# A change to a kernel

A Trainium2 kernel in Tile. Each change is traced through the code before it is run; then its result is given, and at the end why.

## The inputs

From the reference program:

~~~python
D_MODEL = 1024
BATCH = 1
SEQ = 256
DEPTH = 1
HEAD_DIM = 64
N_HEADS_DSA = 8
N_HEADS_MOBA = 8
N_IDX_HEADS = 4
IDX_DIM = 64
DSA_TOPK = 256
MOBA_BLOCK = 256
MOBA_TOPK = 3
N_BUCKETS = 32
MAX_DISTANCE = 128
D_FF = 2816
Q_BLOCK = 128
MOBA_Q_CHUNK = 32
EPS = 1e-6
W_DSA = N_HEADS_DSA * HEAD_DIM
W_MOBA = N_HEADS_MOBA * HEAD_DIM
W_IDX_Q = N_IDX_HEADS * IDX_DIM
SPLIT_SIZES = (W_DSA, W_DSA, W_DSA, W_MOBA, W_MOBA, W_MOBA, W_IDX_Q, IDX_DIM, N_IDX_HEADS, 2 * D_MODEL)
SPLIT_POINTS = tuple(int(v) for v in np.cumsum(SPLIT_SIZES)[:-1])
D_IN = int(sum(SPLIT_SIZES))
DEPTH_2 = 2
N_MIXERS = 2
N_MLA_LAYERS = (DEPTH_2 + 1) // 2
N_SB_LAYERS = DEPTH_2 // 2
BLOCK_Q = 128
MLA_HEADS = 8
MLA_Q_LORA = 384
MLA_KV_LORA = 256
MLA_NOPE = 128
MLA_ROPE = 64
MLA_V = 128
ROPE_THETA = 10000.0
POS_OFFSET_MAX = 4096
SB_HEADS = 8
SB_HEAD_DIM = D_MODEL // SB_HEADS
MEM_LEN = 256
MEM_HEADS = 4
MEM_HEAD_DIM = 128
D_FF_2 = 4 * D_MODEL
NEG_BIG = -1e30
_drawn_inputs = setup_inputs
def setup_inputs(seed=0):
    out = dict(first_inputs(seed))
    for name, value in second_inputs(seed + 1).items():
        if name != "x":
            out[name + "_2"] = value
    return out
def setup_inputs(seed=0):
    import zlib
    import numpy as np
    out = dict(_drawn_inputs(seed))
    spreads = {}
    factors = {'ffn1_norm': 3.446,
     'mix_norm': 3.247,
     'b_gate': 6.108,
     'q_norm_dsa': 8.0,
     'k_norm_dsa': 8.0,
     'q_norm_moba': 8.0,
     'k_norm_moba': 8.0,
     'ffn2_norm': 6.235,
     'rel_bias': 3.632,
     'norm_mix_2': 4.822,
     'norm_cross_2': 8.0,
     'norm_mem_2': 8.0,
     'norm_final_2': 7.877,
     'mla_g_q_2': 8.0,
     'mla_g_kv_2': 8.0,
     'norm_mlp_2': 8.0}
    for name, (base, spread) in spreads.items():
        noise = np.random.default_rng([zlib.crc32(name.encode()), seed]).standard_normal(out[name].shape)
        drawn = base * np.exp(spread * noise) if base else spread * noise
        out[name] = __import__('jax').numpy.asarray(drawn.astype(out[name].dtype))
    for name, factor in factors.items():
        out[name] = (out[name] * factor).astype(out[name].dtype)
    return out
~~~

## The kernel

This version passes the check below. Parts that the changes do not touch are left out, as marked.

~~~python
import math
from collections import deque
from contextlib import ExitStack
import numpy as np
import concourse.bass as bass
from concourse import mybir
FT = mybir.dt.float32
FR = mybir.dt.float32r
I32 = mybir.dt.int32
AF = mybir.ActivationFunctionType
OP = mybir.AluOpType
AX = mybir.AxisListType
EPS = 1e-6
BIG = -1e38
NEG = -1e30
GONE = -3e38
D = 1024
DFF = 2816
DMLP = 4096
NW = 4
PIECE = 1024
NRAW = 5
WARM = 50
class Arena:
    def __init__(self, tile, elems, slot):
        self.tile = tile
        self.SLOT = slot // 32
        self.n = elems // 32
        self.free_at = [0] * self.n
        self.used = [False] * self.n
        self.clock = 0
        self.live = 0
    def alloc(self, elems):
        n = -(-elems // 32)
        best = None
        for o in range(0, self.n - n + 1, self.SLOT if n >= self.SLOT else 4):
            if any(self.used[o:o + n]):
                continue
            s0 = o // self.SLOT * self.SLOT
            fresh = 0 if n >= self.SLOT else not any(self.used[s0:s0 + self.SLOT])
            key = (fresh, max(self.free_at[o:o + n]))
            if best is None or key < best[:2]:
                best = (*key, o)
        assert best is not None, f"arena is full: {n * 32} wanted, {self.live * 32} of {self.n * 32} live"
        o = best[2]
        for i in range(o, o + n):
            self.used[i] = True
        self.live += n
        return Buf(self, o, n, elems)
class Buf:
    def __init__(self, arena, o, n, elems):
        self.arena, self.o, self.n = arena, o, n
        self.ap = arena.tile[:, o * 32:o * 32 + elems]
    def v(self, pat=None, **kw):
        return self.ap if pat is None else self.ap.rearrange(pat, **kw)
    def free(self):
        a = self.arena
        a.clock += 1
        for i in range(self.o, self.o + self.n):
            a.used[i] = False
            a.free_at[i] = a.clock
        a.live -= self.n
class Banks:
    def __init__(self, tiles):
        self.tiles = tiles
        self.free_list = deque(range(len(tiles)))
    def alloc(self):
        assert self.free_list, "no PSUM bank"
        return Bank(self, self.free_list.popleft())
class Bank:
    def __init__(self, pool, i):
        self.pool, self.i = pool, i
        self.ap = pool.tiles[i]
    def free(self):
        self.pool.free_list.append(self.i)
class Block:
    pass
class Stream:
    def __init__(self, nc, raw, high, low, plan):
        self.nc, self.raw, self.high, self.low = nc, raw, high, low
        self.plan = plan
        self.pieces = [(b, o, src, shape) for b, (_, ps) in enumerate(plan) for (o, src, shape) in ps]
        self.loaded = 0
        self.split_piece = 0
        self.prepared = 0
        self.taken = 0
        self.free_slots = deque(range(NW))
        self.slots = {}
    def load(self, n):
        for _ in range(n):
            self._load()
    def start(self, n):
        for _ in range(n):
            self._prep()
    def _raw(self, j, shape):
        n = int(np.prod(shape))
        ap = self.raw[:, (j % NRAW) * PIECE:(j % NRAW) * PIECE + n]
        if len(shape) == 2:
            ap = ap.rearrange("p (a b) -> p a b", a=shape[0])
        return ap
    def _load(self):
        j = self.loaded
        if j < len(self.pieces):
            _, _, src, shape = self.pieces[j]
            self.nc.sync.dma_start(self._raw(j, shape), src)
            self.loaded += 1
    def _prep(self):
        b = self.prepared
        s = self.free_slots.popleft()
        self.slots[b] = s
        while self.split_piece < len(self.pieces) and self.pieces[self.split_piece][0] == b:
            j = self.split_piece
            _, o, _, shape = self.pieces[j]
            n = int(np.prod(shape))
            r = self._raw(j, (n,))
            h = self.high[:, s * 2048 + o:s * 2048 + o + n]
            lo = self.low[:, s * 2048 + o:s * 2048 + o + n]
            self.nc.scalar.activation(h, r, AF.Copy)
            self.nc.vector.tensor_sub(lo, r, h.bitcast(FT))
            self.split_piece += 1
            self._load()
        self.prepared += 1
    def next(self, key):
        assert self.plan[self.taken][0] == key, (self.plan[self.taken][0], key)
        b = self.taken
        self.taken += 1
        blk = Block()
        s = self.slots.pop(b)
        n = max(o + int(np.prod(sh)) for o, _, sh in self.plan[b][1])
        hi = self.high[:, s * 2048:s * 2048 + n]
        lo = self.low[:, s * 2048:s * 2048 + n]
        blk.h, blk.l = hi, lo
        def view(pat, **kw):
            return hi.rearrange(pat, **kw), lo.rearrange(pat, **kw)
        def done():
            self.free_slots.append(s)
            while self.free_slots and self.prepared < len(self.plan):
                self._prep()
        blk.view, blk.done = view, done
        return blk
def row_view(w, r0, nk, c0, n):
    ncol = w.shape[-1]
    return bass.AP(tensor=w.tensor, offset=w.offset + r0 * ncol + c0, ap=[[ncol, 128], [128 * ncol, nk], [1, n]])
def blk_rows(w, r0, nk, c0, n):
    step = max(1, PIECE // n)
    ps = []
    for k in range(0, nk, step):
        m = min(step, nk - k)
        ps.append((k * n, row_view(w, r0 + k * 128, m, c0, n), (m, n)))
    return ps
def col_blocks(key, w, c0, n, nk=8):
    return [(key, blk_rows(w, k * 128, min(4, nk - k), c0, n)) for k in range(0, nk, 4)]
def make_plan(a):
    plan = []
    def ffn(key, gu, down, n):
        gu, down = gu[0], down[0]
        def U(c):
            for k in (0, 4):
                plan.append((key + "u", [(0, row_view(gu, k * 128, 4, c * 256, 256), (4, 256)),
                                         (1024, row_view(gu, k * 128, 4, DFF + c * 256, 256), (4, 256))]))
        def Dn(c):
            plan.append((key + "d", blk_rows(down, c * 256, 2, 0, 1024)))
        for c in range(n):
            U(c)
            if c >= 2:
                Dn(c - 2)
        Dn(n - 2)
        Dn(n - 1)
    def mlp(key, wi, wo):
        for c in range(9):
            if c < 8:
                plan.extend(col_blocks(key + "u", wi, c * 512, 512))
            if c >= 1:
                for k in (0, 2):
                    plan.append((key + "d", blk_rows(wo, ((c - 1) * 4 + k) * 128, 2, 0, 1024)))
    def rows_out(key, w, nk):
        for k in range(0, nk, 2):
            plan.append((key, blk_rows(w, k * 128, 2, 0, 1024)))
    def cross(key, i):
        plan.extend(col_blocks(key + "q", a["xa_w_q_2"][i], 0, 512))
        if i:
            for c in (0, 256):
                plan.append((key + "k", blk_rows(a["xa_w_kv_2"][i], 0, 8, c, 256)))
        plan.extend(col_blocks(key + "v", a["xa_w_kv_2"][i], 512, 512))
        rows_out(key + "o", a["xa_w_o_2"][i], 4)
# ... lines 186 to 209 left out
    def uq_part(k, h0, nh, c0, n):
        return bass.AP(tensor=uq.tensor, offset=uq.offset + k * 128 * 1536 + h0 * 192 + c0,
                       ap=[[1536, 128], [192, nh], [1, n]])
# ... lines 213 to 230 left out
    def __init__(self, width):
        self.width = width
        self.queue = deque()
        self.active = []
    def add(self, *gens):
        self.queue.extend(gens)
# ... lines 237 to 252 left out
    def drain(self):
        while self.queue or self.active:
            self.step()
def fused_kernel(ctx, tc, a, out):
    nc = tc.nc
    PE, ACT, DVE, POOL = nc.tensor, nc.scalar, nc.vector, nc.gpsimd
    ctx.enter_context(tc.manual_schedule())
    sb = ctx.enter_context(tc.tile_pool(name="sb", bufs=1))
    psp = ctx.enter_context(tc.tile_pool(name="ps", bufs=1, space=bass.MemoryType.PSUM))
    drp = ctx.enter_context(tc.tile_pool(name="dr", bufs=1, space=bass.MemoryType.DRAM))
    raw = sb.tile([128, NRAW * PIECE], FT, name="raw")
    wh = sb.tile([128, NW * 2048], FR, name="wh")
    wl = sb.tile([128, NW * 2048], FR, name="wl")
    hres = sb.tile([128, 2, D], FT, name="hres")
    gain = sb.tile([128, D], FT, name="gain")
    FRN = 12416
    FTN = 14720
    fr_tile = sb.tile([128, FRN], FR, name="fr_tile")
    ft_tile = sb.tile([128, FTN], FT, name="ft_tile")
    fr = Arena(fr_tile, FRN, 2048)
    ft = Arena(ft_tile, FTN, 1024)
    banks = Banks([psp.tile([128, 512], FT, name=f"bank{i}") for i in range(8)])
    identf = sb.tile([128, 128], FT, name="identf")
    identr = sb.tile([128, 128], FR, name="identr")
    mhalf = sb.tile([128, 8], FT, name="mhalf")
    cmask = sb.tile([128, 256], FT, name="cmask")
    tri = sb.tile([128, 128], FT, name="tri")
    mones = sb.tile([128, 128], FT, name="mones")
    smask = sb.tile([128, 128], FR, name="smask")
    hgain = sb.tile([128, 4], FT, name="hgain")
    cq = sb.tile([128, 2, 64], FT, name="cq")
    sq = sb.tile([128, 2, 64], FT, name="sq")
    ck = sb.tile([128, 2, 64], FT, name="ck")
    sk = sb.tile([128, 2, 64], FT, name="sk")
    bvec = drp.tile([16, 512], FT, name="bvec")
    bskew = drp.tile([16, 128 * 385], FT, name="bskew")
    def bcast_row(src, n, off=0):
        return bass.AP(tensor=src.tensor, offset=src.offset + off, ap=[[0, 128], [1, n]])
    W = Stream(nc, raw, wh, wl, make_plan(a))
    nc.sync.dma_start(hres[:, 0, 0:512], a["x"][0, 0:128, 0:512])
    nc.sync.dma_start(hres[:, 0, 512:1024], a["x"][0, 0:128, 512:1024])
    nc.sync.dma_start(gain, bcast_row(a["ffn1_norm"], D))
    W.load(2)
    nc.sync.dma_start(hres[:, 1, :], a["x"][0, 128:256, :])
    W.load(NRAW - 2)
    jp = ft.alloc(128)
    POOL.iota(jp.ap.bitcast(I32), pattern=[[1, 128]], base=0, channel_multiplier=-1)
    DVE.tensor_scalar(identf, jp.ap.bitcast(I32), 0.0, None, op0=OP.is_equal)
    DVE.memset(mhalf, -0.5)
    DVE.tensor_scalar(identr, jp.ap.bitcast(I32), 0.0, None, op0=OP.is_equal)
    def small_loads():
        for i, nm in enumerate(("q_norm_dsa", "k_norm_dsa", "q_norm_moba", "k_norm_moba")):
            g = a[nm]
            for s in range(2):
                POOL.dma_start(hgain[s * 64:(s + 1) * 64, i:i + 1],
                               bass.AP(tensor=g.tensor, offset=g.offset, ap=[[1, 64], [1, 1]]))
        DVE.memset(rb.ap[0:64], NEG)
        POOL.dma_start(rb.ap[0:32], a["rel_bias"])
        POOL.dma_start(oh.ap[0:33], a["onehot"])
        POOL.dma_start(pi.ap.bitcast(I32), bass.AP(tensor=a["positions_2"].tensor, offset=a["positions_2"].offset,
                                                   ap=[[1, 128], [128, 2]]))
        POOL.dma_start(fi.ap, bcast_row(a["inv_freq"], 32))
    rb, oh, pi, fi = ft.alloc(16), ft.alloc(384), ft.alloc(2), ft.alloc(32)
    def late_consts():
        DVE.memset(cmask[:, 0:128], 0.0)
        DVE.tensor_scalar(cmask[:, 128:256], jp.ap.bitcast(I32), 0.0, BIG, op0=OP.is_gt, op1=OP.mult)
        DVE.tensor_scalar(tri, jp.ap.bitcast(I32), 0.0, -1.0, op0=OP.is_le, op1=OP.mult)
        DVE.memset(mones, -1.0)
        DVE.tensor_scalar(smask, jp.ap.bitcast(I32), 0.0, NEG, op0=OP.is_le, op1=OP.mult)
        jp.free()
        for i in (0, 2):
            POOL.tensor_scalar(hgain[:, i:i + 1], hgain[:, i:i + 1], 0.125, None, op0=OP.mult)
        p = banks.alloc()
        PE.matmul(p.ap[0:16, 0:384], rb.ap[0:33], oh.ap[0:33], start=True, stop=True)
        bs = ft.alloc(384)
        ACT.activation(bs.ap[0:16], p.ap[0:16, 0:384], AF.Copy)
        p.free()
        POOL.dma_start(bvec[:, 0:384], bs.ap[0:16])
        POOL.dma_start(bass.AP(tensor=bskew.tensor, offset=bskew.offset, ap=[[128 * 385, 16], [385, 128], [1, 383]]),
                       bass.AP(tensor=bvec.tensor, offset=bvec.offset, ap=[[512, 16], [0, 128], [1, 383]]))
        rb.free()
        oh.free()
# ... lines 335 to 341 left out
        scale = 192.0 ** -0.5
# ... lines 343 to 346 left out
        kk, rr, tr = ft.alloc(64), ft.alloc(64), ft.alloc(64)
# ... lines 348 to 365 left out
        for b in (pi, fi, pf, ang, kk, rr, tr):
            b.free()
    def load_gain(src, off=0):
        POOL.dma_start(gain, bcast_row(src, D, off))
    def mm3(o, ah, al, bh, bl, first, last):
        PE.matmul(o, ah, bh, start=first, stop=False)
        PE.matmul(o, ah, bl, start=False, stop=False)
        PE.matmul(o, al, bh, start=False, stop=last)
    class Pair:
        def __init__(self, nk):
            self.nk = nk
            self.bh, self.bl = fr.alloc(nk * 256), fr.alloc(nk * 256)
            self.h = self.bh.v("p (t k c) -> p t k c", t=2, k=nk)
            self.l = self.bl.v("p (t k c) -> p t k c", t=2, k=nk)
        def st(self, t, k):
            return self.h[:, t, k, :], self.l[:, t, k, :]
        def both(self, k):
            return self.h[:, :, k, :], self.l[:, :, k, :]
        def put(self, t, k0, nk, src):
            h, lo = self.h[:, t, k0:k0 + nk, :], self.l[:, t, k0:k0 + nk, :]
            s = src.rearrange("p (k c) -> p k c", k=nk)
            ACT.activation(h, s, AF.Copy)
            DVE.tensor_sub(lo, s, h.bitcast(FT))
        def free(self):
            self.bh.free()
            self.bl.free()
    class Norm:
        def __init__(self, t, x, dst):
            self.t, self.x, self.dst = t, x, dst
            self.ss = ft.alloc(4)
            self.xn = ft.alloc(D)
        def square(self, n):
            s = slice(n * 512, (n + 1) * 512)
            ACT.activation(self.xn.ap[:, s], self.x[:, s], AF.Square, scale=1.0 / 32,
                           accum_out=self.ss.ap[:, n:n + 1])
        def scale(self):
            s = self.ss.ap
            POOL.tensor_scalar(s[:, 2:3], s[:, 0:1], s[:, 1:2], EPS, op0=OP.add, op1=OP.add)
            POOL.tensor_tensor(s[:, 3:4], s[:, 2:3], mhalf[:, 0:1], op=OP.pow)
            for n in range(2):
                c = slice(n * 512, (n + 1) * 512)
                DVE.scalar_tensor_tensor(self.xn.ap[:, c], self.x[:, c], s[:, 3:4], gain[:, c],
                                         op0=OP.mult, op1=OP.mult)
        def tr(self):
            for n in range(2):
                p = banks.alloc()
                for j in range(4):
                    k = n * 4 + j
                    PE.transpose(p.ap[:, j * 128:(j + 1) * 128], self.xn.ap[:, k * 128:(k + 1) * 128], identf)
                self.dst.put(self.t, n * 4, 4, p.ap)
                p.free()
            self.xn.free()
            self.ss.free()
    class Boundary:
        def __init__(self, factor, next_gain, dst=None):
            self.factor, self.next_gain = factor, next_gain
            self.dst = dst
            self.norms = [None, None]
            self.release = None
        def resid(self, t, n, bank):
            s = slice(n * 512, (n + 1) * 512)
            DVE.scalar_tensor_tensor(hres[:, t, s], bank.ap, self.factor, hres[:, t, s], op0=OP.mult, op1=OP.add)
            bank.free()
        def square(self, t, n):
            if self.norms[t] is None:
                if self.dst is None:
                    self.dst = Pair(8)
                self.norms[t] = Norm(t, hres[:, t, :], self.dst)
            self.norms[t].square(n)
        def scale(self, t):
            self.norms[t].scale()
            if t == 1 and self.next_gain is not None:
                self.next_gain()
        def tr(self, t):
            self.norms[t].tr()
            if t == 1 and self.release:
                self.release()
    def final_rows(blks, lhs, t, n, bank, start, mid=None):
        m = len(blks) * 2
        for i, b in enumerate(blks):
            h, lo = b.view("p (k c) -> p k c", k=2)
            s = slice(n * 512, (n + 1) * 512)
            if mid and i == len(blks) - 1:
                mid()
            for k in range(2):
                ah, al = lhs(t, i, k)
                mm3(bank.ap, ah, al, h[:, k, s], lo[:, k, s], start and i == 0 and k == 0, i * 2 + k == m - 1)
    def finish(run, bd, release):
        for n in range(2):
            bk = run(0, n)
# ... lines 456 to 465 left out
        bd.release = release
    def chunk(key, act, n, bd=None, evac=None, nk=8, width=4, view=None, step=None, fine=False):
        pb = [banks.alloc(), banks.alloc()]
        o = [p.ap[:, 0:n] for p in pb]
        nb = nk // width
        def part(b, t, i):
            h, lo = view(b) if view else b.view("p (k c) -> p k c", k=width)
            for k in range(width):
                ah, al = act.st(t, i * width + k)
                mm3(o[t], ah, al, h[:, k], lo[:, k], i == 0 and k == 0, i == nb - 1 and k == width - 1)
                if fine and k == width // 2 - 1:
                    step()
        if bd is not None:
            bs = [W.next(key) for _ in range(nb)]
            for i, b in enumerate(bs):
                if i == nb - 1:
                    h, lo = view(b) if view else b.view("p (k c) -> p k c", k=width)
                    for k in range(width):
                        if k == (width // 2 if n == 512 else width - 1):
                            bd.tr(1)
                        ah, al = act.st(0, i * width + k)
                        mm3(o[0], ah, al, h[:, k], lo[:, k], i == 0 and k == 0, k == width - 1)
                else:
                    part(b, 0, i)
            evac(0, pb[0])
            for i, b in enumerate(bs):
                part(b, 1, i)
            evac(1, pb[1])
            for b in bs:
                b.done()
        else:
            for i in range(nb):
                b = W.next(key)
                for t in range(2):
                    part(b, t, i)
                    if i == nb - 1:
                        evac(t, pb[t])
                    if step:
                        step()
                b.done()
    def wide(act, bks, groups, blk, i, nb, width=4, step=None):
        for q, (p, half, cols) in enumerate(groups):
            for k in range(width):
                wH, wL = cols(blk, k)
                ah, al = act.both(i * width + k)
                o = p.ap[:, half * 256:(half + 1) * 256]
                PE.matmul(o, wH, ah, start=i == 0 and k == 0 and half == 0, stop=False, skip_group_check=True)
                PE.matmul(o, wH, al, start=False, stop=False, skip_group_check=True)
                PE.matmul(o, wL, ah, start=False, stop=i == nb - 1 and k == width - 1, skip_group_check=True)
            if step and q % 2:
                step()
    def hidden_parts(T, x, k0, nk):
        h = T.h[:, :, k0:k0 + nk, :].rearrange("p t k c -> p k t c")
        lo = T.l[:, :, k0:k0 + nk, :].rearrange("p t k c -> p k t c")
        v = x.ap.rearrange("p (k t c) -> p k t c", k=nk, t=2)
        ACT.activation(h, v, AF.Copy)
        DVE.tensor_sub(lo, v, h.bitcast(FT))
    def ffn(key, act, bd_in, bd_out, next_set, mid=None, beside=None, NC=11):
        acc = {}
        hT = {}
        pend = []
        def step():
            if pend:
                pend.pop(0)()
        def first():
            hid = [None, None]
            def evac(t, p):
                x = hid[t] = ft.alloc(256)
                ACT.activation(x.ap, p.ap[:, 0:256], AF.Silu)
                DVE.tensor_mul(x.ap, x.ap, p.ap[:, 256:512])
                p.free()
            def tr():
                p = banks.alloc()
                T = hT[0] = Pair(2)
                for t in range(2):
                    for k in range(2):
                        PE.transpose(p.ap[:, (t * 2 + k) * 128:(t * 2 + k + 1) * 128],
                                     hid[t].ap[:, k * 128:(k + 1) * 128], identf)
                    hid[t].free()
                ACT.activation(T.bh.ap, p.ap, AF.Copy)
                DVE.tensor_sub(T.bl.ap, p.ap, T.bh.ap.bitcast(FT))
                p.free()
            def view(b):
                return b.view("p (g k c) -> p k g c", g=2, k=4)
            chunk(key + "u", act, 512, bd=bd_in, evac=evac, view=view)
            pend.append(tr)
        def U(c):
            pg, pu = banks.alloc(), banks.alloc()
            def cols(g, j):
                s = slice(j * 128, (j + 1) * 128)
                def f(b, k):
                    h, lo = b.view("p (g k c) -> p g k c", g=2, k=4)
                    return h[:, g, k, s], lo[:, g, k, s]
                return f
            groups = [((pg, pu)[g], j, cols(g, j)) for g in range(2) for j in range(2)]
            bs = []
            for i in range(2):
                b = W.next(key + "u")
                wide(act, None, groups, b, i, 2, step=step)
                if i == 0:
                    b.done()
            x = ft.alloc(512)
            ACT.activation(x.ap, pg.ap, AF.Silu)
            DVE.tensor_mul(x.ap, x.ap, pu.ap)
            pg.free()
            pu.free()
            b.done()
            def parts():
                hT[c] = Pair(2)
                hidden_parts(hT[c], x, 0, 2)
                x.free()
            pend.append(parts)
        def down_part(c, b, t, first):
            h, lo = b.view("p (k c) -> p k c", k=2)
            for k in range(2):
                ah, al = hT[c].st(t, k)
                for n in range(2):
                    s = slice(n * 512, (n + 1) * 512)
                    mm3(acc[t, n].ap, ah, al, h[:, k, s], lo[:, k, s], first and k == 0, False)
        first()
        for t in range(2):
            for n in range(2):
                acc[t, n] = banks.alloc()
        for c in range(1, NC):
            U(c)
            if c == 4 and mid:
                mid()
            if beside and c >= 2:
                next(beside, None)
            if c >= 2:
                b = W.next(key + "d")
                down_part(c - 2, b, 0, c == 2)
                step()
                down_part(c - 2, b, 1, c == 2)
                b.done()
                hT.pop(c - 2).free()
        act.free()
        ACT.preload_act_table_set(next_set)
        bs = [W.next(key + "d"), W.next(key + "d")]
        def run(t, n, mid=None):
            final_rows(bs, lambda t, i, k: hT[NC - 2 + i].st(t, k), t, n, acc[t, n], False, mid)
            return acc[t, n]
        def release():
            for b in bs:
                b.done()
            for c in (NC - 2, NC - 1):
                hT.pop(c).free()
        finish(run, bd_out, release)
    def mlp(key, act, bd_in, bd_out):
        acc = {}
        hT = {}
        pend = []
        def step():
            if pend:
                pend.pop(0)()
        def first():
            hid = [None, None]
            def evac(t, p):
                x = hid[t] = ft.alloc(512)
                ACT.activation(x.ap, p.ap, AF.Relu)
                DVE.tensor_mul(x.ap, x.ap, x.ap)
                p.free()
            def tr(t):
                if 0 not in hT:
                    hT[0] = Pair(4)
                x = hid[t]
                p = banks.alloc()
                for k in range(4):
                    PE.transpose(p.ap[:, k * 128:(k + 1) * 128], x.ap[:, k * 128:(k + 1) * 128], identf)
                x.free()
                hT[0].put(t, 0, 4, p.ap)
                p.free()
            chunk(key + "u", act, 512, bd=bd_in, evac=evac)
            pend.extend([lambda: tr(0), lambda: tr(1)])
        def U(c):
            pb = [banks.alloc(), banks.alloc()]
            def cols(j):
                s = slice(j * 128, (j + 1) * 128)
                def f(b, k):
                    h, lo = b.view("p (k c) -> p k c", k=4)
                    return h[:, k, s], lo[:, k, s]
                return f
            groups = [(pb[j // 2], j % 2, cols(j)) for j in range(4)]
            for i in range(2):
                b = W.next(key + "u")
                wide(act, None, groups, b, i, 2, step=step)
                if i == 0:
                    b.done()
            xs = []
            for p in pb:
                x = ft.alloc(512)
                ACT.activation(x.ap, p.ap, AF.Relu)
                DVE.tensor_mul(x.ap, x.ap, x.ap)
                p.free()
                xs.append(x)
            b.done()
            def parts(j):
                if c not in hT:
                    hT[c] = Pair(4)
                hidden_parts(hT[c], xs[j], j * 2, 2)
                xs[j].free()
            pend.extend([lambda: parts(0), lambda: parts(1)])
        def down_part(c, b, i, t):
            h, lo = b.view("p (k c) -> p k c", k=2)
            for k in range(2):
                ah, al = hT[c].st(t, i * 2 + k)
                for n in range(2):
                    s = slice(n * 512, (n + 1) * 512)
                    mm3(acc[t, n].ap, ah, al, h[:, k, s], lo[:, k, s], c == 0 and i == 0 and k == 0, False)
# ... lines 675 to 688 left out
        bs = [W.next(key + "d"), W.next(key + "d")]
        def run(t, n, mid=None):
            final_rows(bs, lambda t, i, k: hT[7].st(t, i * 2 + k), t, n, acc[t, n], False, mid)
            return acc[t, n]
        def release():
            for b in bs:
                b.done()
            hT.pop(7).free()
        finish(run, bd_out, release)
    def softmax_rows(ps, add, L, nm, c0, n, col):
        DVE.tensor_tensor_reduce(out=L[:, c0:c0 + n], in0=ps[:, c0:c0 + n], in1=add, op0=OP.add, op1=OP.min,
                                 scale=-1.0, scalar=3e38, accum_out=nm[:, col:col + 1])
    def exp_rows(L, nm, c0, n, col):
        ACT.activation(L[:, c0:c0 + n], L[:, c0:c0 + n], AF.Exp, bias=nm[:, col:col + 1], scale=-1.0,
                       accum_out=nm[:, 2 + col:3 + col])
    def causal_finish(S, add0, add1, v_at, put, done_add=lambda: None):
# ... lines 705 to 720 left out
        PT = ft.alloc(384)
# ... lines 722 to 734 left out
        def __init__(self, pair, k, half=None):
            self.pair, self.k = pair, k
            self.rows = slice(0, 128) if half is None else slice(half * 64, half * 64 + 64)
        def __call__(self, o):
            h, lo = self.pair.both(self.k)
            h, lo = h[self.rows], lo[self.rows]
            s = o.ap[self.rows, 0:256].rearrange("p (t c) -> p t c", t=2)
            ACT.activation(h, s, AF.Copy)
            DVE.tensor_sub(lo, s, h.bitcast(FT))
    def mixer(act, bd_in, bd_out):
        heads, chain, norms = Side(6), Side(1), Side(4)
        def step():
            norms.step()
            heads.step()
            chain.step()
# ... lines 750 to 752 left out
        def idx_evac(t, p):
            x = idx[t] = ft.alloc(388)
            ACT.activation(x.ap[:, 0:320], p.ap[:, 0:320], AF.Copy)
            ACT.activation(x.ap[:, 320:384], p.ap[:, 256:320], AF.Copy)
            ACT.activation(x.ap[:, 384:388], p.ap[:, 320:324], AF.Copy)
            p.free()
        def indexer():
# ... lines 760 to 771 left out
            for t in range(2):
                n = 128 * (t + 1)
                acc[t] = ft.alloc(n)
                for s in range(2):
# ... lines 776 to 779 left out
                    R = ft.alloc(2 * n)
# ... lines 781 to 802 left out
            ready.add("msel")
        def qk_evac(dst, tag, col):
            def f(t, p):
                ss, y, junk = ft.alloc(16), ft.alloc(512), ft.alloc(64)
# ... lines 807 to 829 left out
            return f
        def v_evac(dst, tag):
            def f(t, p):
                ACT.activation(dst.ap[:, t * 512:(t + 1) * 512], p.ap, AF.Copy)
                p.free()
                ready.add((tag, "v", t))
            return f
        order = [("b", h) for h in range(8)] + [("a", h) for h in range(8)]
        def load_bias(i):
            if i < 16:
                w, h = order[i]
                bias[i] = ft.alloc(256)
                hb = h + (0 if w == "a" else 8)
                s = bskew[hb:hb + 1, :]
                POOL.dma_start(bias[i].ap, bass.AP(tensor=s.tensor, offset=s.offset + 127, ap=[[384, 128], [1, 256]]))
        def head(i):
# ... lines 846 to 852 left out
            S = banks.alloc()
# ... lines 854 to 857 left out
            B = bias.pop(i)
# ... lines 859 to 862 left out
        g = {}
        def gate_chunk(c, bd=None):
            w, n = c // 2, c % 2
            s = slice(n * 512, (n + 1) * 512)
            if n == 0:
                for t in range(2):
                    g[t, w] = ft.alloc(D)
            def evac(t, p):
                DVE.tensor_add(g[t, w].ap[:, s], p.ap, gain[:, s])
                p.free()
            chunk("g", act, 512, bd=bd, evac=evac, step=step)
        def sigmoid(w):
            for n in range(2):
                for t in range(2):
                    c = slice(n * 512, (n + 1) * 512)
                    ACT.activation(g[t, w].ap[:, c], g[t, w].ap[:, c], AF.Sigmoid)
        gate_chunk(2, bd=bd_in)
# ... lines 880 to 921 left out
        def mix_tr(t, n):
            p = banks.alloc()
            for j in range(4):
                c = n * 512 + j * 128
                PE.transpose(p.ap[:, j * 128:(j + 1) * 128], g[t, 0].ap[:, c:c + 128], identf)
            mT.put(t, n * 4, 4, p.ap)
            p.free()
# ... lines 929 to 942 left out
        def after():
            count[0] += 1
            if count[0] in (2, 4):
                pend.pop(0)()
# ... lines 947 to 949 left out
        pb = [banks.alloc(), banks.alloc()]
        bs = [W.next("wo"), W.next("wo")]
        def part(t, o, i, b):
            h, lo = b.view("p (k c) -> p k c", k=4)
            for k in range(4):
                ah, al = mT.st(t, i * 4 + k)
                mm3(o.ap, ah, al, h[:, k], lo[:, k], i == 0 and k == 0, i == 1 and k == 3)
# ... lines 957 to 968 left out
        bs = [W.next("wo"), W.next("wo")]
        pb = [banks.alloc(), banks.alloc()]
# ... lines 971 to 976 left out
        h, lo = bs[1].view("p (k c) -> p k c", k=4)
# ... lines 978 to 985 left out
        def release():
            bs[0].done()
            bs[1].done()
            mT.free()
        bd_out.release = release
    def rows_finish(key, oT, bd_out, step=None, nk=8):
        acc = {}
        for t in range(2):
# ... lines 994 to 1007 left out
        return acc
    def rows_last(key, oT, acc, bd_out, step=None, nk=8):
        bs = [W.next(key), W.next(key)]
        def run(t, n, mid=None):
            final_rows(bs, lambda t, i, k: oT.st(t, nk - 4 + i * 2 + k), t, n, acc[t, n], nk == 4, mid)
            return acc[t, n]
        def release():
            for b in bs:
                b.done()
            oT.free()
        finish(run, bd_out, release)
    def mla(act, bd_in, bd_out, mem):
# ... lines 1020 to 1027 left out
        def lat_norm(p, n, y, g0):
            ss = ft.alloc(4)
            ACT.activation(y.ap[:, 0:n], p.ap[:, 0:n], AF.Square, accum_out=ss.ap[:, 0:1])
            POOL.tensor_scalar(ss.ap[:, 1:2], ss.ap[:, 0:1], 1.0 / n, EPS, op0=OP.mult, op1=OP.add)
            POOL.tensor_tensor(ss.ap[:, 2:3], ss.ap[:, 1:2], mhalf[:, 0:1], op=OP.pow)
            DVE.scalar_tensor_tensor(y.ap[:, 0:n], p.ap[:, 0:n], ss.ap[:, 2:3], gq.ap[:, g0:g0 + n],
                                     op0=OP.mult, op1=OP.mult)
            ss.free()
        def evac_a(t, p):
# ... lines 1037 to 1045 left out
            p.free()
            def tr():
                q = banks.alloc()
                for j in range(3):
                    PE.transpose(q.ap[:, j * 128:(j + 1) * 128], y.ap[:, j * 128:(j + 1) * 128], identf)
                if t == 0:
                    lat["kv"] = Pair(2)
                lat["kv"].put(t, 0, 2, q.ap[:, 0:256])
                ACT.activation(kpv[:, t, :], q.ap[:, 256:384], AF.Copy)
                q.free()
                y.free()
            pend.append(tr)
        def evac_b(t, p):
            y = ft.alloc(384)
            lat_norm(p, 384, y, 0)
            p.free()
            def tr():
                q = banks.alloc()
                for j in range(3):
                    PE.transpose(q.ap[:, j * 128:(j + 1) * 128], y.ap[:, j * 128:(j + 1) * 128], identf)
                if t == 0:
                    lat["q"] = Pair(3)
                lat["q"].put(t, 0, 3, q.ap[:, 0:384])
                q.free()
                y.free()
# ... lines 1071 to 1073 left out
        def step():
            if pend:
                pend.pop(0)()
# ... lines 1077 to 1106 left out
        def head(h):
            pair, half = divmod(h, 2)
            r = slice(half * 64, half * 64 + 64)
            qp = qpT.ap[r, pair * 256:(pair + 1) * 256]
            S = banks.alloc()
            PE.matmul(S.ap[:, 0:128], qnv[:, h, 0:128], knv[:, h, 0:128], start=True, stop=False,
                      skip_group_check=True)
            PE.matmul(S.ap[:, 128:384], qnv[:, h, 128:256], knv[:, h, :], start=False, stop=False,
                      skip_group_check=True)
            PE.matmul(S.ap[:, 0:128], qp[:, 0:128], kpe.ap[r, 0:128], start=False, stop=True, skip_group_check=True)
            PE.matmul(S.ap[:, 128:384], qp[:, 128:256], kpe.ap[r, :], start=False, stop=True, skip_group_check=True)
            yield from causal_finish(S, cmask[:, 128:256], cmask, lambda s: vv[:, s, h, :], PutO(oT, h))
# ... lines 1119 to 1136 left out
        def rope_tr(t):
            p = banks.alloc()
            for j in range(4):
                PE.transpose(p.ap[:, j * 128:(j + 1) * 128], ys[t].ap[:, j * 128:(j + 1) * 128], identf)
            ACT.activation(qpT.v("p (j t c) -> p j t c", j=4, t=2)[:, :, t, :],
                           p.ap.rearrange("p (j c) -> p j c", j=4), AF.Copy)
            p.free()
            ys[t].free()
# ... lines 1145 to 1172 left out
    mem_rstd = sb.tile([128, 4], FT, name="mem_rstd")
# ... lines 1174 to 1223 left out
    def cross(key, act, bd_in, bd_out, mem):
# ... lines 1225 to 1230 left out
        def evac_q(t, p):
            y = qn[t] = ft.alloc(512)
            ACT.activation(y.ap, p.ap, AF.Copy, scale=128.0 ** -0.5)
            p.free()
        chunk(key + "q", act, 512, bd=bd_in, evac=evac_q)
        act.free()
        def q_tr():
            for t in range(2):
                p = banks.alloc()
                for h in range(4):
                    PE.transpose(p.ap[:, h * 128:(h + 1) * 128], qn[t].ap[:, h * 128:(h + 1) * 128], identf)
                ACT.activation(qv[:, :, t, :], p.ap.rearrange("p (h c) -> p h c", h=4), AF.Copy)
                p.free()
                qn[t].free()
            return
            yield
        side.add(q_tr())
        ready = [False]
        def head(h):
            S = banks.alloc()
# ... lines 1251 to 1268 left out
            PT = ft.alloc(512)
# ... lines 1270 to 1286 left out
        def evac_v(t, p):
            ACT.activation(vv[:, t, :, :], p.ap.rearrange("p (h c) -> p h c", h=4), AF.Copy)
            p.free()
# ... lines 1290 to 1297 left out
    def sb_mixer(act, bd_in, bd_out, mem):
# ... lines 1299 to 1329 left out
        for half in range(2):
            V = ft.alloc(1024)
            vv = V.v("p (t h c) -> p t h c", t=2, h=4)
            frees.append(V)
            def evac_v(t, p):
                ACT.activation(vv[:, t], p.ap.rearrange("p (h c) -> p h c", h=4), AF.Copy)
                p.free()
# ... lines 1337 to 1340 left out
            for j in range(2):
                T = {}
# ... lines 1343 to 1357 left out
                def last(T=T, left=left):
                    left[0] -= 1
                    if not left[0]:
                        T["sq"].free()
                        T["sk"].free()
# ... lines 1363 to 1368 left out
        side.add(mem_prep(1, mem))
        acc = rows_finish("so", oT, bd_out, side.step)
        side.drain()
        for b in frees:
            b.free()
        rows_last("so", oT, acc, bd_out)
    class Last(Boundary):
        def tr(self, t):
            n = self.norms[t]
            if t == 1:
                self.release()
            for c in range(2):
                s = slice(c * 512, (c + 1) * 512)
                nc.sync.dma_start(out[0, t * 128:(t + 1) * 128, s], n.xn.ap[:, s])
            n.xn.free()
            n.ss.free()
        def square(self, t, n):
            if self.norms[t] is None:
                self.norms[t] = Norm(t, hres[:, t, :], None)
            self.norms[t].square(n)
    def gains(src, i=0):
        return lambda: load_gain(src, i * D)
    b0 = Boundary(1.0, gains(a["mix_norm"]))
    warm = banks.alloc()
    for _ in range(WARM):
        PE.transpose(warm.ap[:, 0:128], identf, identf)
    warm.free()
    for t in range(2):
        for n in range(2):
            b0.square(t, n)
        b0.scale(t)
        if t == 0:
            b0.tr(0)
        W.start(1)
    b1 = Boundary(0.5, gains(a["b_gate"], 1))
    small_loads()
    ffn("f1", b0.dst, b0, b1, "sigmoid_and_others", mid=late_consts)
    b2 = Boundary(1.0, gains(a["norm_mix_2"]))
    mixer(b1.dst, b1, b2)
    b3 = Boundary(0.5, gains(a["norm_cross_2"]))
    mem = Memory()
    ffn("f2", b2.dst, b2, b3, "natural_log_exp_and_others", beside=mem_prep(0, mem))
    b4 = Boundary(1.0, gains(a["norm_mlp_2"]))
    mla(b3.dst, b3, b4, mem)
    b5 = Boundary(1.0, gains(a["norm_mix_2"], 1))
    cross("x0", b4.dst, b4, b5, mem)
    b6 = Boundary(1.0, gains(a["norm_cross_2"], 1))
    mlp("m0", b5.dst, b5, b6)
    b7 = Boundary(1.0, gains(a["norm_mlp_2"], 1))
    sb_mixer(b6.dst, b6, b7, mem)
    b8 = Boundary(1.0, gains(a["norm_final_2"]))
    cross("x1", b7.dst, b7, b8, mem)
    b9 = Last(1.0, None)
    mlp("m1", b8.dst, b8, b9)
    b9.tr(1)
_INS = ['x', 'ffn1_norm', 'ffn1_w_gu', 'ffn1_w_down', 'mix_norm', 'w_in', 'b_gate', 'q_norm_dsa', 'k_norm_dsa',
        'q_norm_moba', 'k_norm_moba', 'w_branch_dsa', 'w_branch_moba', 'w_out', 'ffn2_norm', 'ffn2_w_gu',
# ... lines 1426 to 1428 left out
def constants():
    inv = (10000.0 ** (-np.arange(0, 64, 2, dtype=np.float64) / 64)).astype(np.float32)[None, :]
    hot = np.zeros((33, 384), np.float32)
    for j in range(383):
        d = 255 - j
# ... lines 1434 to 1442 left out
def build(arrays):
    import concourse.bacc as bacc
    import concourse.tile as tile
    nc = bacc.Bacc("TRN2", target_bir_lowering=False, num_devices=1)
    a = {k[3:]: nc.dram_tensor(k, v.shape, mybir.dt.from_np(v.dtype), kind="ExternalInput").ap()
         for k, v in arrays.items()}
    out = nc.dram_tensor("out_0", (1, 256, D), FT, kind="ExternalOutput").ap()
    with tile.TileContext(nc) as tc:
        with ExitStack() as ctx:
            fused_kernel(ctx, tc, a, out)
    return nc
def kernel(**inputs):
    from concourse.bass_utils import run_bass_kernel_spmd
    arrays = {"in_" + k: np.ascontiguousarray(inputs[k]) for k in _INS}
    arrays.update({"in_" + k: v for k, v in constants().items()})
    nc = build(arrays)
    r = run_bass_kernel_spmd(nc, [arrays], core_ids=[0])
    return r.results[0]["out_0"]
~~~

## The check

Each version is built for the chip and then run in the instruction-level simulator with its race detector on. The run must end, and the outputs must be finite and agree with the reference within bounds. A version can fail by a data race, a semaphore race, a deadlock, NaN or inf, wrong values, a read of memory that it has not written, or a refusal by the build. The simulator fills memory that was never written with NaN and refuses most reads of bytes that still belong to an earlier tile. Tile gives a tile its slot at its first write; tiles of one tag take their slots in the order in which the code first writes them, while other ready work may be reordered; a deadlock over slots is found when the kernel is built.

## Change 1, to the kernel above

~~~diff
--- before.py
+++ after.py
@@ -20,7 +20,8 @@
 NW = 4
 PIECE = 1024
 NRAW = 5
-WARM = 50
+WARM = 14
+WARM2 = 14
 class Arena:
     def __init__(self, tile, elems, slot):
         self.tile = tile
@@ -89,9 +90,6 @@
     def load(self, n):
         for _ in range(n):
             self._load()
-    def start(self, n):
-        for _ in range(n):
-            self._prep()
     def _raw(self, j, shape):
         n = int(np.prod(shape))
         ap = self.raw[:, (j % NRAW) * PIECE:(j % NRAW) * PIECE + n]
@@ -104,22 +102,26 @@
             _, _, src, shape = self.pieces[j]
             self.nc.sync.dma_start(self._raw(j, shape), src)
             self.loaded += 1
+    def piece(self, engine=None):
+        j = self.split_piece
+        b, o, _, shape = self.pieces[j]
+        if b not in self.slots:
+            self.slots[b] = self.free_slots.popleft()
+        s = self.slots[b]
+        n = int(np.prod(shape))
+        r = self._raw(j, (n,))
+        h = self.high[:, s * 2048 + o:s * 2048 + o + n]
+        lo = self.low[:, s * 2048 + o:s * 2048 + o + n]
+        self.nc.scalar.activation(h, r, AF.Copy)
+        (engine or self.nc.vector).tensor_sub(lo, r, h.bitcast(FT))
+        self.split_piece += 1
+        self._load()
+        if self.split_piece == len(self.pieces) or self.pieces[self.split_piece][0] != b:
+            self.prepared += 1
     def _prep(self):
         b = self.prepared
-        s = self.free_slots.popleft()
-        self.slots[b] = s
-        while self.split_piece < len(self.pieces) and self.pieces[self.split_piece][0] == b:
-            j = self.split_piece
-            _, o, _, shape = self.pieces[j]
-            n = int(np.prod(shape))
-            r = self._raw(j, (n,))
-            h = self.high[:, s * 2048 + o:s * 2048 + o + n]
-            lo = self.low[:, s * 2048 + o:s * 2048 + o + n]
-            self.nc.scalar.activation(h, r, AF.Copy)
-            self.nc.vector.tensor_sub(lo, r, h.bitcast(FT))
-            self.split_piece += 1
-            self._load()
-        self.prepared += 1
+        while self.prepared == b:
+            self.piece()
     def next(self, key):
         assert self.plan[self.taken][0] == key, (self.plan[self.taken][0], key)
         b = self.taken
@@ -291,7 +293,9 @@
     W = Stream(nc, raw, wh, wl, make_plan(a))
     nc.sync.dma_start(hres[:, 0, 0:512], a["x"][0, 0:128, 0:512])
     nc.sync.dma_start(hres[:, 0, 512:1024], a["x"][0, 0:128, 512:1024])
-    nc.sync.dma_start(gain, bcast_row(a["ffn1_norm"], D))
+    grow = ft.alloc(D)
+    nc.sync.dma_start(grow.ap[0:1], bass.AP(tensor=a["ffn1_norm"].tensor, offset=a["ffn1_norm"].offset,
+                                            ap=[[D, 1], [1, D]]))
     W.load(2)
     nc.sync.dma_start(hres[:, 1, :], a["x"][0, 128:256, :])
     W.load(NRAW - 2)
@@ -301,6 +305,7 @@
     DVE.memset(mhalf, -0.5)
     DVE.tensor_scalar(identr, jp.ap.bitcast(I32), 0.0, None, op0=OP.is_equal)
     def small_loads():
+        load_gain(a["mix_norm"])
         for i, nm in enumerate(("q_norm_dsa", "k_norm_dsa", "q_norm_moba", "k_norm_moba")):
             g = a[nm]
             for s in range(2):
@@ -398,13 +403,13 @@
             s = slice(n * 512, (n + 1) * 512)
             ACT.activation(self.xn.ap[:, s], self.x[:, s], AF.Square, scale=1.0 / 32,
                            accum_out=self.ss.ap[:, n:n + 1])
-        def scale(self):
+        def scale(self, gains=(gain[:, 0:512], gain[:, 512:1024])):
             s = self.ss.ap
             POOL.tensor_scalar(s[:, 2:3], s[:, 0:1], s[:, 1:2], EPS, op0=OP.add, op1=OP.add)
             POOL.tensor_tensor(s[:, 3:4], s[:, 2:3], mhalf[:, 0:1], op=OP.pow)
             for n in range(2):
                 c = slice(n * 512, (n + 1) * 512)
-                DVE.scalar_tensor_tensor(self.xn.ap[:, c], self.x[:, c], s[:, 3:4], gain[:, c],
+                DVE.scalar_tensor_tensor(self.xn.ap[:, c], self.x[:, c], s[:, 3:4], gains[n],
                                          op0=OP.mult, op1=OP.mult)
         def tr(self):
             for n in range(2):
@@ -520,7 +525,7 @@
         v = x.ap.rearrange("p (k t c) -> p k t c", k=nk, t=2)
         ACT.activation(h, v, AF.Copy)
         DVE.tensor_sub(lo, v, h.bitcast(FT))
-    def ffn(key, act, bd_in, bd_out, next_set, mid=None, beside=None, NC=11):
+    def ffn(key, act, bd_in, bd_out, next_set, mid=None, beside=None, begin=None, NC=11):
         acc = {}
         hT = {}
         pend = []
@@ -547,7 +552,10 @@
                 p.free()
             def view(b):
                 return b.view("p (g k c) -> p k g c", g=2, k=4)
-            chunk(key + "u", act, 512, bd=bd_in, evac=evac, view=view)
+            if bd_in is None:
+                opening(key + "u", act, evac)
+            else:
+                chunk(key + "u", act, 512, bd=bd_in, evac=evac, view=view)
             pend.append(tr)
         def U(c):
             pg, pu = banks.alloc(), banks.alloc()
@@ -583,6 +591,8 @@
                     s = slice(n * 512, (n + 1) * 512)
                     mm3(acc[t, n].ap, ah, al, h[:, k, s], lo[:, k, s], first and k == 0, False)
         first()
+        if begin:
+            begin()
         for t in range(2):
             for n in range(2):
                 acc[t, n] = banks.alloc()
@@ -1388,21 +1398,81 @@
             self.norms[t].square(n)
     def gains(src, i=0):
         return lambda: load_gain(src, i * D)
-    b0 = Boundary(1.0, gains(a["mix_norm"]))
-    warm = banks.alloc()
-    for _ in range(WARM):
-        PE.transpose(warm.ap[:, 0:128], identf, identf)
-    warm.free()
-    for t in range(2):
-        for n in range(2):
-            b0.square(t, n)
-        b0.scale(t)
-        if t == 0:
-            b0.tr(0)
-        W.start(1)
+    act0 = Pair(8)
+    norms = [Norm(t, hres[:, t, :], act0) for t in range(2)]
+    ones = ft.alloc(128)
+    DVE.memset(ones.ap[0:1], 1.0)
+    pg = [banks.alloc(), banks.alloc()]
+    def warm(n):
+        for _ in range(n):
+            PE.transpose(w.ap[:, 0:128], identf, identf)
+    w = banks.alloc()
+    warm(WARM)
+    for n in range(2):
+        PE.matmul(pg[n].ap, ones.ap[0:1], grow.ap[0:1, n * 512:(n + 1) * 512], start=True, stop=True)
+    warm(WARM2)
+    w.free()
+    ones.free()
+    grow.free()
+    def norm_half(t, n):
+        p = banks.alloc()
+        for j in range(4):
+            k = n * 4 + j
+            PE.transpose(p.ap[:, j * 128:(j + 1) * 128], norms[t].xn.ap[:, k * 128:(k + 1) * 128], identf)
+        act0.put(t, n * 4, 4, p.ap)
+        p.free()
+    def opening(key, act, evac):
+        gains = [p.ap for p in pg]
+        norms[0].square(0)
+        norms[0].square(1)
+        norms[0].scale(gains)
+        W.piece()
+        norm_half(0, 0)
+        W.piece(POOL)
+        norm_half(0, 1)
+        norms[1].square(0)
+        norms[1].square(1)
+        norms[1].scale(gains)
+        W.piece()
+        W.piece()
+        bs = [W.next(key), W.next(key)]
+        pb = [banks.alloc(), banks.alloc()]
+        def part(t, i, g):
+            h, lo = bs[i].view("p (g k c) -> p g k c", g=2, k=4)
+            ks = range(4)
+            o = pb[t].ap[:, g * 256:(g + 1) * 256]
+            ab = [act.st(t, i * 4 + k) for k in ks]
+            for k in ks:
+                PE.matmul(o, ab[k][0], h[:, g, k], start=i == 0 and g == 0 and k == 0, stop=False,
+                          skip_group_check=True)
+            for k in ks:
+                PE.matmul(o, ab[k][1], h[:, g, k], start=False, stop=False, skip_group_check=True)
+            for k in ks:
+                PE.matmul(o, ab[k][0], lo[:, g, k], start=False, stop=i == 1 and k == 3, skip_group_check=True)
+        for i in range(2):
+            for g in range(2):
+                part(0, i, g)
+        norm_half(1, 0)
+        norm_half(1, 1)
+        W.piece()
+        W.piece()
+        evac(0, pb[0])
+        for i in range(2):
+            for g in range(2):
+                part(1, i, g)
+            if i == 0:
+                W.piece()
+                W.piece()
+        evac(1, pb[1])
+        for n in norms:
+            n.xn.free()
+            n.ss.free()
+        for p in pg:
+            p.free()
+        for b in bs:
+            b.done()
     b1 = Boundary(0.5, gains(a["b_gate"], 1))
-    small_loads()
-    ffn("f1", b0.dst, b0, b1, "sigmoid_and_others", mid=late_consts)
+    ffn("f1", act0, None, b1, "sigmoid_and_others", mid=late_consts, begin=small_loads)
     b2 = Boundary(1.0, gains(a["norm_mix_2"]))
     mixer(b1.dst, b1, b2)
     b3 = Boundary(0.5, gains(a["norm_cross_2"]))
~~~

### Trace

**1. Hunks.**
- Constants: `WARM` goes 50 → 14, and `WARM2 = 14` is new.
- `Stream`: `start` goes. `piece(engine)` splits one raw piece and `_prep` loops over it; it touches `raw`, `wh`, `wl`, `slots`, `free_slots`, `prepared`.
- The DMA of ffn1's gain into `gain` becomes a one-row DMA into `grow` (ft arena).
- `small_loads` begins with `load_gain(a["mix_norm"])`.
- `Norm.scale` takes `gains`, by default halves of `gain`.
- `ffn` gains `begin` and, for `bd_in is None`, calls `opening`.
- The tail replaces `b0` with `act0`, two `Norm`s, `ones`, banks `pg`, `norm_half`, `opening`.

**2. Stream bookkeeping.** Block 0 of the plan is `f1u`: two pieces of 4·256 = 1024 at offsets 0 and 1024.
- Piece 0: block 0 is not in `slots`, so it takes slot 0. The next piece is also block 0, so `prepared` stays 0.
- Piece 1 reuses slot 0; the next piece belongs to block 1, so `prepared` = 1.
- Pieces 2 and 3 fill slot 1; `prepared` = 2.
- `bs = [W.next(key), W.next(key)]` pops slots 0 and 1, both complete.
- Pieces 4–5 fill slot 2 and 6–7 slot 3. Four pops from a deque of `NW` = 4 empty it exactly; `prepared` = 4.

`b.done()` appends slot 0, then `_prep` takes b = 4 and loops until `prepared` is 5; the second `done` does block 5. A middle block works alike. At the last block `self.split_piece == len(self.pieces)` short-circuits before the index, and `prepared` rises. U(1) then takes block 2, which plan order also names `f1u`.

**3. Raw ring.** Five pieces are loaded up front. Piece j reads `raw` slot j % 5, and `_load` then issues j+5 into that slot. For j = 1 the readers are ACT and POOL. Is the DMA for piece 6 ordered behind the POOL read? Both are traced instructions on the same tile bytes, and Tile tracks write-after-read across engines, so it waits. DMAs on `sync` depend only on earlier code, so program order yields no cycle.

**4. POOL operand legality.** `tensor_sub(lo, r, h.bitcast(FT))` reads `raw` and `wh` and writes `wl`, all SBUF; the Trainium skill's PSUM page bars GpSimd only from PSUM. The shape is 128 × 1024 on each. The output is float32r, which DVE wrote before. Whether the builder accepts float32r rounding from POOL is not stated by the Trainium skill; a small doubt stays open.

**5. Gain through PE.** `grow.ap[0:1]` is [1, 1024]; the source `[[D, 1], [1, D]]` has the same shape. `ones.ap[0:1]` is [1, 128], memset to 1.0. The matmul contracts K = 1 and gives [128, 512] of fp32, 2 KiB, one bank. Only row 0 of either operand is read, and row 0 is fully written, so no NaN enters. In every row the result is the gain row, with `start=True` clearing the bank. Both operands are fp32, like the existing `rb`/`oh` matmul.

`scale(gains)` then reads `gains[n]` from PSUM as the second tensor, with `self.x` in SBUF. The skill's PSUM page warns that two PSUM tensor inputs make the second read as zeros; here there is one, so the warning does not apply.

**6. Who writes `gain` now?** ffn1's norm no longer reads it. The next printed reader is b1's `scale` with the default halves, wanting `mix_norm`. `begin()` runs right after `first()`, and `load_gain(a["mix_norm"])` writes all 1024 columns. Then `b1.scale(1)` loads `b_gate`. The removed `b0.next_gain` is thus replaced. The default `gains=(gain[:, 0:512], ...)` is evaluated in the class body, after `gain` exists. `small_loads` is called after `load_gain` is defined, and still before `mid` at c == 4, which consumes `rb`, `oh`, `hgain`.

**7. PSUM accumulation in `part`.** Is the g = 1 half lost because only one matmul has `start`? The order for t = 0 is (i, g) = (0,0), (0,1), (1,0), (1,1).
- (0,0), k = 0 starts and clears the bank's bits; columns 0–255 then accumulate.
- (0,1), k = 0 has no start; the bits of columns 256–511 are clear, so it overwrites.
- (1,0) and (1,1) find their bits set and add.

No later `start` falls in this bank. That is the disjoint-column idiom the skill's PSUM page allows. Each half gets 2·4 k-steps of three products: h·h, l·h, h·l, as in `mm3`. The weights `h[:, g, k]` are [128, 256]; gate sits in columns 0–255 and up in 256–511, as `evac` expects.

**8. Order of producers.** Part (0, ·) uses `act.st(0, 0..7)`, written by `norm_half(0, 0)` and `(0, 1)`. Part (1, ·) follows `norm_half(1, 0)` and `(1, 1)`. Each `norm_half` follows its own `scale`, whose inputs are `ss` columns 0 and 1, written by the two squares. `identf` and `mhalf` are written early in the setup. All reads have earlier writers.

**9. Banks.** Peak use in `opening`: `pg` 2, `pb` 2, one transpose bank: 5 of 8. `evac` frees both `pb`, the loop frees `pg`, and then four `acc` banks are taken. U(1) has 4 + 2 + one for `tr` = 7. `w` is freed after the last warm transpose; a later owner's write is ordered by the tile.

**10. ft arena.** `grow` takes slot 0. `jp`, `rb`, `oh`, `pi`, `fi` pack into slot 1 (units 32–59), the first `ss` at 60, `xn` in slot 2. Slot 1 is then full, so the second `ss` opens slot 3 and its `xn` slot 4; `ones` packs into slot 3. That is five of fourteen whole slots. `grow`, `ones`, both `xn` and `ss` are freed, so only allocation positions differ later. Could fragmentation fill the arena in the mixer? Its allocations are partly left out, so the full sum cannot be formed; the printed new allocations are all transient.

**11. Names and removed code.** `norms`, `pg`, `w`, `act0` are bound before `opening` runs; `opening`'s local `gains` shadows only itself. `bd_in` is used in `ffn` only inside `first`. No printed line still uses `b0` or `start`. `act0` is freed by `act.free()`, as `b0.dst` was.

**12. Weighing.** No printed line yields a fault. The riskiest new access is the unstarted g = 1 half in `part`, closed by `start=i == 0 and g == 0 and k == 0` preceding it in the same bank. The remaining doubts are POOL's float32r write and later arena placement. The forecast is a pass.

Verdict before the run: it passes the check (chance of passing: 87 in 100).

### Result

The version passed the check.

## Why change 1 passed

A near version read memory that it had not written, or went out of bounds:

~~~text
RuntimeError: Attempt to read data for sbuf tensor gain_69 (id: 10) accessed memory that's uninitialized
~~~

From that version to this one:

~~~diff
--- before.py
+++ after.py
@@ -306,4 +306,5 @@
     DVE.tensor_scalar(identr, jp.ap.bitcast(I32), 0.0, None, op0=OP.is_equal)
     def small_loads():
+        load_gain(a["mix_norm"])
         for i, nm in enumerate(("q_norm_dsa", "k_norm_dsa", "q_norm_moba", "k_norm_moba")):
             g = a[nm]
~~~

The place that could most easily have broken is the hand-over of `gain`. The old kernel wrote it twice before b1's norm: the start-up DMA of `ffn1_norm`, and `next_gain` of the old `b0`, which loaded `mix_norm` at `t == 1`. The change removes both: the row goes to `grow` and through PE into the `pg` banks, and `Boundary(1.0, gains(a["mix_norm"]))` is gone.

`Norm.scale` now defaults to `gains=(gain[:, 0:512], gain[:, 512:1024])`, and `Boundary.scale` calls it with no argument. b1's own load, of `b_gate`, comes only after its `t == 1` scale, too late for its own reads. The line that keeps this right is `load_gain(a["mix_norm"])` at the head of `small_loads`, run by `begin()` straight after `first()`. It writes all 1024 columns on all 128 partitions.

The near version differs by that one line, and its message names `gain_69` as uninitialized. The reading instruction is not named; b1's first `scale` is the likely reader. The rule, a read needs an earlier write, comes from the message and the check's statement.

The new PSUM half without `start` also holds: columns 256–511 have their bits cleared by the bank's one `start`, as the Trainium skill's PSUM page describes.

The trace in hindsight. The forecast was right. Step 6 decided it: it asked who writes `gain` now, found `begin()` and the `small_loads` line, and noted that the removed `next_gain` is replaced. The near version confirms that this line is needed. Step 12 named the unstarted half in `part` as the riskiest access instead; step 7 closes that soundly.

One clause of step 11 is false: `opening`'s local `gains` does not shadow "only itself" but hides the function `gains(src, i=0)` defined just above it. This is harmless, because `opening` never calls that function and `b1` is built outside it. 

The pass settles two open doubts for the build and simulator: POOL's float32r output in step 4, and the arena placement in step 10. A chip run is not run. Step 6 relies on `finish`, partly left out, for when b1's scale is called; step 10 relies on left-out mixer allocations.

To carry over. When a change moves a shared buffer's first use elsewhere and deletes the object that refilled it, list every remaining reader, default arguments included, and find the write that now precedes the first one.
